# A change to a kernel

A Trainium2 kernel in Tile. Each change is traced through the code before it is run; then its result is given, and at the end why.

## The inputs

From the reference program:

~~~python
D_MODEL = 1024
BATCH = 1
SEQ = 512
DEPTH = 2
MIX_WIDTH = D_MODEL // 2
N_BRANCH = 3
A_HEAD_DIM = 64
A_HEADS = MIX_WIDTH // A_HEAD_DIM
A_WIDTH = A_HEADS * A_HEAD_DIM
A_RANK_W = 64
A_RANK_A = 64
A_RANK_G = 128
A_GN_EPS = 64e-5
B_KEY_DIM = 128
B_VAL_DIM = 128
B_HEADS = MIX_WIDTH // B_VAL_DIM
B_WIDTH = B_HEADS * B_VAL_DIM
B_CHUNK = 64
C_HEAD_DIM = 64
C_HEADS = MIX_WIDTH // C_HEAD_DIM
C_KV_HEADS = 2
C_WIDTH = C_HEADS * C_HEAD_DIM
IDX_HEADS = 4
IDX_DIM = C_HEAD_DIM
TOPK_MAX = 256
Q_BLOCK = 128
ROPE_THETA = 10000.0
D_FF = 2816
CONV_WIDTH = 3
NORM_EPS = 1e-6
A_COLS = 3 * A_WIDTH + A_RANK_W + A_RANK_A + A_RANK_G
B_COLS = 4 * B_WIDTH
C_COLS = C_WIDTH + 2 * C_KV_HEADS * C_HEAD_DIM + IDX_HEADS * IDX_DIM + IDX_DIM + IDX_HEADS
GATE_COLS = N_BRANCH * D_MODEL
IN_COLS = A_COLS + B_COLS + C_COLS + GATE_COLS
kernel_name = 'hybrid_rwkv7_hgrn2_dsa_block'
F32 = jnp.float32
_drawn_inputs = setup_inputs
def setup_inputs(seed: int = 0) -> dict:
    key = jax.random.key(seed)
    ks = iter(jax.random.split(key, 32))
    def nrm(shape, scale):
        return jax.random.normal(next(ks), shape, F32) * scale
    def uni(shape, lo, hi):
        return jax.random.uniform(next(ks), shape, F32, lo, hi)
    f2 = 2 * D_FF
    return {
        'x': nrm((BATCH, SEQ, D_MODEL), 1.0),
        'norm_mix_g': 1.0 + nrm((DEPTH, D_MODEL), 0.02),
        'w_in': nrm((DEPTH, D_MODEL, IN_COLS), D_MODEL ** -0.5),
        'a_mu': uni((DEPTH, A_COLS), 0.0, 1.0),
        'a_w0': uni((DEPTH, A_WIDTH), -5.0, 0.0),
        'a_w_up': nrm((DEPTH, A_RANK_W, A_WIDTH), 0.5 * A_RANK_W ** -0.5),
        'a_a0': nrm((DEPTH, A_WIDTH), 0.5),
        'a_a_up': nrm((DEPTH, A_RANK_A, A_WIDTH), 0.5 * A_RANK_A ** -0.5),
        'a_g_up': nrm((DEPTH, A_RANK_G, A_WIDTH), A_RANK_G ** -0.5),
        'a_k_k': 0.85 + nrm((DEPTH, A_WIDTH), 0.05),
        'a_k_a': 1.0 + nrm((DEPTH, A_WIDTH), 0.05),
        'a_r_k': nrm((DEPTH, A_HEADS, A_HEAD_DIM), 0.1),
        'a_gn_g': 1.0 + nrm((DEPTH, A_WIDTH), 0.02),
        'a_gn_b': nrm((DEPTH, A_WIDTH), 0.02),
        'b_lb_logits': nrm((DEPTH, B_HEADS * B_KEY_DIM), 1.0),
        'b_gn_g': 1.0 + nrm((DEPTH, B_WIDTH), 0.02),
        'w_branch': nrm((DEPTH, N_BRANCH, MIX_WIDTH, D_MODEL), MIX_WIDTH ** -0.5),
        'w_o': nrm((DEPTH, D_MODEL, D_MODEL), D_MODEL ** -0.5),
        'norm_ffn_g': 1.0 + nrm((DEPTH, D_MODEL), 0.02),
        'w_up': nrm((DEPTH, D_MODEL, f2), D_MODEL ** -0.5),
        'conv_w': nrm((DEPTH, CONV_WIDTH, f2), CONV_WIDTH ** -0.5),
        'conv_b': nrm((DEPTH, f2), 0.02),
        'w_down': nrm((DEPTH, D_FF, D_MODEL), D_FF ** -0.5),
        'norm_final_g': 1.0 + nrm((D_MODEL,), 0.02),
    }
def setup_inputs(seed=0):
    import zlib
    import numpy as np
    out = dict(_drawn_inputs(seed))
    spreads = {}
    factors = {'a_w_up': 3.794,
     'a_k_k': 3.387,
     'a_gn_g': 5.715,
     'a_gn_b': 5.148,
     'b_gn_g': 5.258,
     'norm_final_g': 8.461,
     'norm_ffn_g': 5.02,
     'conv_b': 4.824}
    for name, (base, spread) in spreads.items():
        noise = np.random.default_rng([zlib.crc32(name.encode()), seed]).standard_normal(out[name].shape)
        drawn = base * np.exp(spread * noise) if base else spread * noise
        out[name] = __import__('jax').numpy.asarray(drawn.astype(out[name].dtype))
    for name, factor in factors.items():
        out[name] = (out[name] * factor).astype(out[name].dtype)
    return out
~~~

## The kernel

This version passes the check below. Parts that the changes do not touch are left out, as marked.

~~~python
import math
from contextlib import ExitStack, contextmanager
import numpy as np
import concourse.bass as bass
import concourse.tile as tile
from concourse import mybir
from concourse._compat import with_exitstack
F32 = mybir.dt.float32
F32R = mybir.dt.float32r
I32 = mybir.dt.int32
AF = mybir.ActivationFunctionType
ALU = mybir.AluOpType
PSUM = bass.MemoryType.PSUM
P = 128
D = 1024
T = 512
KT = D // P
DEPTH = 2
MW = 512
D_FF = 2816
NF = D_FF // P
A0, B0, C0, G0 = 0, 1792, 3840, 4932
NORM_EPS = 1e-6
A_GN_EPS = 64e-5
CH = 64
NCH = T // CH
NEG = -1e30
FILL = -3e38
SENT = -3.3e38
TOPK = 128
NT, NRAW, NHL, NRT = 46, 3, 5, 3
class Meter:
    def __init__(self, engine):
        self.engine, self.t, self.slack = engine, 0.0, 0.0
    def matmul(self, out, lhsT, rhs, **kw):
        m, n = (math.prod(a.shape[1:]) for a in (lhsT, rhs))
        if rhs.dtype == F32R:
            cost = max(n, 256) / 2400
        else:
            cost = max(n / 600, 0.2 if m > 64 else 0.025)
        self.t += cost
        self.slack += cost * max(0.0, 1.0 - lhsT.shape[0] * m / 8192)
        return self.engine.matmul(out, lhsT, rhs, **kw)
    def transpose(self, *args, **kw):
        self.t += 0.11
        return self.engine.transpose(*args, **kw)
# ... lines 47 to 50 left out
    def step(gen):
        t0, s0 = meter.t, meter.slack
        try:
            wait = next(gen)
        except StopIteration:
            wait = None
        return meter.t - t0, meter.slack - s0, wait
# ... lines 58 to 93 left out
BURST = 0.3
def shape_constants():
    p = np.arange(P)
    cols, parts = {}, []
    def add(name, a):
        a = np.ascontiguousarray(a, np.float32).reshape(P, -1)
        cols[name] = (sum(x.shape[1] for x in parts), a.shape[1])
        parts.append(a)
# ... lines 102 to 123 left out
    rope = np.stack([cos[p % 32], np.where(p[:, None] % 64 < 32, -1.0, 1.0) * sin[p % 32]])
    return np.concatenate(parts, 1), cols, np.ascontiguousarray(rope, np.float32)
CONST, CCOL, ROPE = shape_constants()
CHEAD = CCOL["headsum"][0]
VEC, CONV = {}, 4 * 2 * NF
def _vec_cols():
    at = 0
    for name, n in (("norm_mix_g", 8), ("a_mu", 14), ("a_w0", 4), ("a_a0", 4), ("a_k_k", 4), ("a_k_a", 4),
                    ("a_r_k", 4), ("a_gn_g", 4), ("a_gn_b", 4), ("lb0", 4), ("lb1", 4), ("b_gn_g", 4),
                    ("norm_ffn_g", 8), ("norm_final_g", 8)):
        VEC[name] = (at, n)
        at += n
    return at
NVEC = _vec_cols()
def lay_vectors(g):
    cols = []
    for lay in range(DEPTH):
        rows = {"lb0": g["b_lb_logits"][0], "lb1": g["b_lb_logits"][lay], "norm_final_g": g["norm_final_g"]}
        for name in VEC:
            v = rows[name] if name in rows else g[name][lay]
            cols.append(v.reshape(-1, P).T)
        for j in range(3):
            cols.append(g["conv_w"][lay, j].reshape(-1, P).T)
        cols.append(g["conv_b"][lay].reshape(-1, P).T)
    return np.ascontiguousarray(np.concatenate(cols, 1))
@with_exitstack
def tile_hybrid_trunk(ctx: ExitStack, tc: tile.TileContext, x, vectors, w_in, a_w_up, a_a_up, a_g_up, w_branch, w_o,
# ... lines 151 to 153 left out
    cp = ctx.enter_context(tc.tile_pool(name="cp", bufs=1))
    hp = ctx.enter_context(tc.tile_pool(name="hp", bufs=1))
    wp = ctx.enter_context(tc.tile_pool(name="wp", bufs=2))
    mm = ctx.enter_context(tc.tile_pool(name="mm", bufs=2, space=PSUM))
    lx = [ctx.enter_context(tc.tile_pool(name=f"lx{i}", bufs=3, space=PSUM)) for i in range(2)]
# ... lines 159 to 161 left out
    def prio(kind):
        at[now[-1]] = tc.cur_priority
        now.append(kind)
        tc.cur_priority = at[kind]
        try:
            yield
        finally:
            at[now.pop()] = tc.cur_priority
            tc.cur_priority = at[now[-1]]
    def bank():
        return mm.tile([P, T], F32, name="acc")
    def lane_bank(i):
        return lambda: lx[i].tile([P, T], F32, name=f"lane{i}")
    mbank = lane_bank(0)
    headsel = None
    def tap(name, ap, lo=None):
        if taps and name in taps:
            nc.sync.dma_start(taps[name], ap)
    cst = cp.tile([P, CONST.shape[1]], F32, name="cst")
    vct = cp.tile([P, vectors.shape[1]], F32, name="vct")
    act.dma_start(vct, vectors)
    act.dma_start(cst[:, :CHEAD], consts[:, :CHEAD])
    def cc(name):
        o, n = CCOL[name]
        return cst[:, o:o + n]
# ... lines 187 to 189 left out
    mk = cp.tile([P, 5, 32], I32, name="upmask")
    def row_tiles(tag, dt=F32):
        return [hp.tile([P, T], dt, name=f"{tag}{k}") for k in range(KT)]
# ... lines 193 to 196 left out
    pbd = [cp.tile([P, 4, P], F32, name=f"pbd{i}") for i in range(2)]
    for t_ in pbd:
        pool.memset(t_, 0.0)
    def rsqrt(y, t, x):
        dve.tensor_scalar(y.bitcast(I32), x.bitcast(I32), 1, None, op0=ALU.logical_shift_right)
        dve.tensor_scalar(y.bitcast(I32), y.bitcast(I32), -1, 0x5f3759df, op0=ALU.mult, op1=ALU.add)
        for _ in range(3):
            dve.tensor_mul(t, y, y)
            dve.scalar_tensor_tensor(t, t, -0.5, x, op0=ALU.mult, op1=ALU.mult)
            dve.scalar_tensor_tensor(y, t, 1.5, y, op0=ALU.add, op1=ALU.mult)
    def group_sums(ps, sq, sel, n):
        for w in range(4):
            pe.matmul(ps[:, n * w:n * w + n], sq[:, w * P:(w + 1) * P], sel, start=True, stop=True)
    def spread(ps, y, n):
        m = P // n
        for w in range(4):
            for i in range(n):
                pe.matmul(ps[m * i:m * i + m, w * P:(w + 1) * P], y[:, n * w + i:n * w + i + 1].to_broadcast([P, m]),
                          ident, start=True, stop=True)
    def split(hi, lo, src, eng=None):
        act.copy(hi, src)
        (eng or pool).tensor_sub(lo, src, hi.bitcast(F32))
    ahead = []
    def wload(src):
        if ahead:
            return ahead.pop(0)
        kk, n = src.shape[0] // P, src.shape[1]
        per = max(512 // n, 1)
        parts = []
        with prio("feed"):
            raw = wp.tile([P, 1024], F32, name="wraw", bufs=NRAW)
            vr = raw[:, :kk * n].rearrange("p (k n) -> p k n", n=n)
            nc.sync.dma_start(vr, src.rearrange("(k p) n -> p k n", p=P))
            for k0 in range(0, kk, per):
                k1 = min(k0 + per, kk)
                hi = wp.tile([P, 512], F32R, name="whi", bufs=NHL)
                lo = wp.tile([P, 512], F32R, name="wlo", bufs=NHL)
                vh, vl = (t_[:, :(k1 - k0) * n].rearrange("p (k n) -> p k n", n=n) for t_ in (hi, lo))
                split(vh, vl, vr[:, k0:k1])
                parts += [(vh[:, k], vl[:, k]) for k in range(k1 - k0)]
        return parts
    def big(ps, src, xh, xl, k0=0, first=True, last=True, c0=0, w=None):
        w = w or wload(src)
        n = ps.shape[0]
        for k, (wh, wl) in enumerate(w):
            pe.matmul(ps, wh[:, c0:c0 + n], xh[k0 + k], start=first and k == 0, stop=False)
            pe.matmul(ps, wh[:, c0:c0 + n], xl[k0 + k], start=False, stop=False)
            pe.matmul(ps, wl[:, c0:c0 + n], xh[k0 + k], start=False, stop=last and k == len(w) - 1)
            yield 0.0
    vecs = []
    for lay in range(depth):
        o = lay * (NVEC + CONV)
        vecs.append((vct[:, o:o + NVEC], vct[:, o + NVEC:o + NVEC + CONV].rearrange("p (a b) -> p a b", a=4),
                     cp.tile([P, 64], F32, name=f"vex{lay}")))
    def col(lay, name, i=0):
        o, _ = VEC[name]
        return vecs[lay][0][:, o + i:o + i + 1]
    EX = {}
# ... lines 255 to 257 left out
    def ex(lay, name, i=0):
        o, _ = EX[name]
        return vecs[lay][2][:, o + i:o + i + 1]
    def derive(lay):
        v, _, e = vecs[lay]
        def vv(name):
            o, n = VEC[name]
            return v[:, o:o + n]
        def ee(name):
            o, n = EX[name]
            return e[:, o:o + n]
# ... lines 269 to 274 left out
        if lay > 0:
            d = cp.tile([P, 12], F32, name=f"lbt{lay}")
# ... lines 277 to 284 left out
    for lay in range(depth):
        derive(lay)
    class Norm:
        def __init__(self, pool_, lay, name, hh=None, hl=None):
            self.pool, self.lay, self.name, self.hh, self.hl = pool_, lay, name, hh, hl
            self.acc = pool_.tile([P, T], F32, name="nacc", bufs=1)
        def take(self, k):
            g = col(self.lay, self.name, k)
            act.activation(self.hh[k], h[k], AF.Copy, scale=g)
            dve.scalar_tensor_tensor(self.hl[k], h[k], g, self.hh[k].bitcast(F32), op0=ALU.mult, op1=ALU.subtract)
            self.square(k)
        def square(self, k):
            if k == 0:
                act.activation(self.acc, h[k], AF.Square)
            else:
                sq = self.pool.tile([P, T], F32, name="nsq", bufs=2)
                act.activation(sq, h[k], AF.Square)
                dve.tensor_add(self.acc, self.acc, sq)
        def rows(self):
            rb = cp.tile([P, T], F32, name="nrb")
            ss = mbank()
            group_sums(ss, self.acc, ones[:, 0:1], 1)
            st = self.pool.tile([P, 12], F32, name="nst", bufs=1)
            ms, tt, y1 = (st[:, 4 * i:4 * i + 4] for i in range(3))
            dve.tensor_scalar(ms, ss[:, 0:4], 1.0 / D, NORM_EPS, op0=ALU.mult, op1=ALU.add)
            rsqrt(y1, tt, ms)
            ps = mbank()
            spread(ps, y1, 1)
            dve.tensor_copy(rb, ps)
            self.rb = rb
        def scaled(self, k, u):
            dve.scalar_tensor_tensor(u, h[k], col(self.lay, self.name, k), self.rb, op0=ALU.mult, op1=ALU.mult)
    feed = dict(left=0, src=None, rb=None, tmp=None, then=None, side=None, bank=None)
    def late_bank():
        n = [0]
        def take():
            n[0] += 1
            return bank() if n[0] < 3 else lane_bank(1)()
        return take
    def gates(lay, n, dst):
        g0 = G0 + n * D
        for d in range(KT):
            ps = bank()
            yield from big(ps, w_in[lay, :, g0 + d * P:g0 + d * P + P], uh, ul)
            t_ = rp.tile([P, T], F32, name="rt", bufs=NRT)
            with prio("feed"):
                act.activation(t_, ps, AF.Tanh, scale=0.5)
            act.dma_start(dst[d], t_)
    def merge(lay, n, ys, th, mg, done=None):
# ... lines 334 to 337 left out
        for half in range(4):
            w = wload(w_branch[lay, n, :, half * 256:(half + 1) * 256])
            for j in range(2):
                d = half * 2 + j
                t_ = mg[d] if n == 2 else rp.tile([P, T], F32, name="rt", bufs=NRT)
# ... lines 343 to 352 left out
                with prio("feed"):
# ... lines 354 to 356 left out
                    if done:
                        done(d)
    def project(src, use):
        nonlocal uh, ul
        late = feed["left"] > 0
        ps = feed["bank"]() if late else bank()
        n = src.shape[1]
        ps = ps if n == P else ps[:n]
        if late:
            yield from big(ps, src, *feed["src"])
            feed["left"] -= 1
        else:
            yield from big(ps, src, uh, ul)
        with prio("feed"):
            if late:
                t_ = feed["tmp"]()
                dve.tensor_mul(t_, ps, feed["rb"])
                ps = t_
            r = use(ps)
        if late:
            feed["side"](feed["left"])
            if feed["left"] == 0:
                uh, ul = feed["then"]()
        return r
    def project_c(lay, st):
        hs = row_tiles("h", F32R)
        st.update(q=hs, kh=[t2(f"kh{i}", F32R) for i in range(2)], kl=[t2(f"kl{i}", F32R) for i in range(2)],
                  qi=[t2(f"ci{i}") for i in range(2)], kid=t2("cki"), vn=t2("cvn"),
                  win=mp.tile([P, 4, 4], F32, name="win"))
        cos, sin = t2("cos"), t2("sin")
        act.dma_start(cos, rope_cs[0])
        act.dma_start(sin, rope_cs[1])
        kid, win = st["kid"], st["win"]
        every, lo_, hi_ = slice(0, P), slice(0, 64), slice(64, P)
        c0 = C0
        def rope(ps, n, outs):
            ts = rp.tile([P, T], F32, name="rt", bufs=NRT)
            act.copy(ts[:n], ps[:n])
            tw = rp.tile([P, T], F32, name="rt", bufs=NRT)
            for b in range(n // 32):
                act.dma_start(tw[32 * (b ^ 1):32 * (b ^ 1) + 32], ts[32 * b:32 * b + 32])
            a = rp.tile([P, T], F32, name="ra")
            pool.tensor_mul(a[:n], ts[:n], cos[:n])
            dve.tensor_mul(tw[:n], tw[:n], sin[:n])
            for dst, r in outs:
                dve.tensor_add(dst, a[r], tw[r])
        def keys(ps):
            kd = [t2("kd") for _ in range(2)]
            rope(ps, P, [(kd[0][0:64], lo_), (kd[0][64:P], lo_), (kd[1][0:64], hi_), (kd[1][64:P], hi_)])
            for i in range(2):
                split(st["kh"][i], st["kl"][i], kd[i])
        def queries(j):
            def use(ps):
                qf = t2("qf")
                rope(ps, P, [(qf, every)])
                a, b = st["q"][2 * j], st["q"][2 * j + 1]
                act.copy(a[lo_], qf[lo_])
                pool.tensor_sub(a[hi_], qf[lo_], a[lo_].bitcast(F32))
                act.copy(b[hi_], qf[hi_])
                pool.tensor_sub(b[lo_], qf[hi_], b[hi_].bitcast(F32))
            return use
        def index_keys(ps):
            act.activation(wis[64:68], ps[64:68], AF.Copy, scale=0.0625)
            rope(ps, 64, [(kid[0:64], lo_), (kid[64:P], lo_)])
        wis, vt = t2("wis"), t2("vt")
        def cols(o, n=P):
            return w_in[lay, :, c0 + o:c0 + o + n]
        for j in range(2):
            yield from project(cols(768 + P * j), lambda ps: rope(ps, P, [(st["qi"][j], every)]))
        yield from project(cols(1024, 68), index_keys)
        yield from project(cols(640), lambda ps: act.copy(vt, ps))
        pw = bank()
        for tb in range(4):
            pe.transpose(pw[:, 4 * tb:4 * tb + 4], wis[64:68, tb * P:(tb + 1) * P], ident[64:68, 64:68])
        with prio("feed"):
            dve.tensor_copy(win, pw[:, 0:16].rearrange("p (b c) -> p b c", b=4))
        yield 0.0
        yield from project(cols(512), keys)
        pv = bank()
        for tb in range(4):
            pe.transpose(pv[:, tb * P:(tb + 1) * P], vt[:, tb * P:(tb + 1) * P], ident)
        with prio("feed"):
            dve.tensor_copy(st["vn"], pv)
        yield 0.0
        for j in range(4):
            yield from project(cols(P * j), queries(j))
    def select(st, tb, cbank):
        qi, kid, win = st["qi"], st["kid"], st["win"]
        S = P * (tb + 1)
        sc = t2("sc")
        for ih in range(4):
            b = 64 * (ih % 2)
            ps = cbank()
            pe.matmul(ps[:, :S], qi[ih // 2][b:b + 64, tb * P:(tb + 1) * P], kid[b:b + 64, :S], start=True, stop=True)
            rl = t2("rl")
            act.activation(rl[:, :S], ps[:, :S], AF.Relu)
            wc = win[:, tb, ih:ih + 1]
            if ih == 0:
                dve.tensor_scalar_mul(sc[:, :S], rl[:, :S], wc)
            else:
                dve.scalar_tensor_tensor(sc[:, :S], rl[:, :S], wc, sc[:, :S], op0=ALU.mult, op1=ALU.add)
            yield 0.8
        dve.tensor_add(sc[:, S - P:S], sc[:, S - P:S], cc("causal_fill"))
        m8 = mp.tile([P, 8], F32, name="m8")
        for _ in range(TOPK // 8):
            dve.max(m8, sc[:, :S])
            dve.match_replace(sc[:, :S], m8, sc[:, :S], SENT)
            yield S * 2.1e-3 + 0.3
        dve.tensor_scalar(sc[:, :S], sc[:, :S], SENT, NEG, op0=ALU.not_equal, op1=ALU.mult)
        st["bias", tb] = sc
    def attend(st, tb, lbank, y):
        q, kh, kl = st["q"], st["kh"], st["kl"]
        vn = st["vn"].rearrange("p (b c) -> p b c", b=4)
        if tb == 0:
            y.update({i: t2(f"yc{i}") for i in range(4)})
        bias = st["bias", tb] if tb else cc("causal_neg")
        S = P * (tb + 1)
        c_ = slice(tb * P, (tb + 1) * P)
        for kv in range(2):
            pr = [t2("pr") for g in range(4)]
            for g in range(4):
                hd = 4 * kv + g
# ... lines 479 to 482 left out
                st_ = mp.tile([P, 4], F32, name="cst", bufs=4)
# ... lines 484 to 493 left out
            def values(sb):
                for par in range(2):
                    pe.matmul(yp[64 * par:64 * par + 64, :256], vn[:, sb, kv * 64:kv * 64 + 64],
                              pts[sb][:, par * 256:par * 256 + 256], start=(sb == 0), stop=(sb == tb))
            for sb in range(tb + 1):
                pt = lbank()
                for g in range(4):
                    pe.transpose(pt[:, ((g % 2) * 2 + g // 2) * P:((g % 2) * 2 + g // 2 + 1) * P],
                                 pr[g][:, sb * P:(sb + 1) * P], ident)
                pts.append(t2("pts"))
                act.copy(pts[sb], pt)
                yield 0.4
                if sb:
                    values(sb - 1)
                    yield 0.3
            yield 0.6
            values(tb)
            for i in range(2):
                act.copy(y[2 * kv + i][:, c_], yp[:, i * P:(i + 1) * P])
        if tb == 3:
            tap("yc", y[0])
        yield 0.5
    DC = -math.exp(-0.5)
    def shift_mix(lay, mt, dst):
        def use(ps):
            act.activation(dst, ps, AF.Copy, scale=ex(lay, "omu", mt))
            dve.scalar_tensor_tensor(dst[:, 1:], ps[:, :T - 1], col(lay, "a_mu", mt), dst[:, 1:], op0=ALU.mult,
                                     op1=ALU.add)
        return use
    def common_a(lay, st):
        wa, gd = t2("wa"), t2("gd")
        for j, dst in enumerate((wa, gd)):
            yield from project(w_in[lay, :, A0 + 1536 + P * j:A0 + 1664 + P * j], shift_mix(lay, 12 + j, dst))
        act.activation(wa[0:64], wa[0:64], AF.Tanh)
        act.activation(gd, gd, AF.Tanh, scale=0.5)
        dve.tensor_scalar(gd, gd, 0.5, 0.5, op0=ALU.mult, op1=ALU.add)
        st["com"] = (wa, gd)
    def project_a(lay, pr, st):
        ts = []
        for i, nm in enumerate("rkv"):
            c0 = A0 + 512 * i + P * pr
            ts.append(t2(f"a{nm}"))
            yield from project(w_in[lay, :, c0:c0 + P], shift_mix(lay, 4 * i + pr, ts[-1]))
        st["rkv", pr] = ts
    def pair_a(lay, pr, st, lane, mbank, y):
        s2 = t2
        cbank = mbank
        r, k, v = st["rkv", pr]
        wa, gd = st["com"]
        c_ = slice(pr * P, (pr + 1) * P)
        wup = mp.tile([P, 2, P], F32, name="wug", bufs=2)
        with prio("feed"):
            act.dma_start(wup[0:64, 0], a_w_up[lay, :, c_])
            act.dma_start(wup[64:P, 0], a_a_up[lay, :, c_])
            act.dma_start(wup[:, 1], a_g_up[lay, :, c_])
        def ch(t):
            return t.rearrange("p (c t) -> p c t", t=CH)
        zw = mbank()
        pe.matmul(zw, wup[0:64, 0], wa[0:64], start=True, stop=True)
        ld = s2("ld")
        act.activation(ld, zw, AF.Tanh, bias=ex(lay, "w0h", pr), scale=0.5)
        dve.tensor_scalar(ld, ld, 0.5 * DC, 0.5 * DC, op0=ALU.mult, op1=ALU.add)
        cum = s2("cum")
        reset = s2("reset")
        pool.memset(reset, 1.0)
        pool.memset(ch(reset)[:, :, 0:1], 0.0)
        dve.tensor_tensor_scan(cum, reset, ld, 0.0, ALU.mult, ALU.add)
        za = mbank()
        pe.matmul(za, wup[64:P, 0], wa[64:P], start=True, stop=True)
        th = s2("ath")
        act.activation(th, za, AF.Tanh, bias=ex(lay, "a0h", pr), scale=0.5)
        gam = mp.tile([P, NCH, CH + 1], F32, name=f"gam{lane}")
        pool.memset(gam[:, :, 0:1], 1.0)
        act.activation(gam[:, :, 1:], ch(cum), AF.Exp)
        ig = s2("ig")
        act.activation(ig, cum, AF.Exp, scale=-1.0)
        yield 0.7
        sq = s2("asq")
        act.activation(sq, k, AF.Square, scale=col(lay, "a_k_k", pr))
        ks = mbank()
        group_sums(ks, sq, headsel, 2)
        rs = mp.tile([P, 24], F32, name=f"ars{lane}")
# ... lines 576 to 579 left out
        spread(kb, rs[:, 8:16], 2)
        kkn = s2("kkn")
        dve.scalar_tensor_tensor(kkn, k, col(lay, "a_k_k", pr), kb, op0=ALU.mult, op1=ALU.mult)
        km = s2("km")
        dve.tensor_scalar(km, th, ex(lay, "kah", pr), ex(lay, "okah", pr), op0=ALU.mult, op1=ALU.add)
        dve.tensor_mul(km, km, k)
        dve.tensor_scalar(th, th, 0.5, 0.5, op0=ALU.mult, op1=ALU.add)
        yield 3.0
        AR = [s2("AR").rearrange("p (c a t) -> p c a t", a=2, t=CH) for _ in range(2)]
        BK = [s2("BK").rearrange("p (c a t) -> p c a t", a=2, t=CH) for _ in range(2)]
# ... lines 590 to 600 left out
        def AR_(rows, c):
            return AR[c // 4][rows, c % 4]
        def BK_(rows, c):
            return BK[c // 4][rows, c % 4]
        def pack(name, n):
            p_ = s2(name).rearrange("p (n c t) -> p n c t", n=2, t=32)
            return [p_[:, i] for i in range(n)]
        (N, U), (Tt, X) = pack("NU", 2), pack("TX", 2)
        L21 = mp.tile([P, NCH, 32], F32, name=f"L21{lane}")
        def half_bank():
            return mbank()[:, :P].rearrange("p (c t) -> p c t", t=32)
        def bc(name):
            return cc(name).unsqueeze(1).to_broadcast([P, 4, 32])
        def quad(fn, n):
            for c in range(4):
                for q in range(4):
                    fn(c, q, slice(32 * q, 32 * q + 32))
                if c % 2:
                    yield n if c == 3 else 0.0
        def sub(q):
            return slice(64 * (q // 2), 64 * (q // 2) + 64), slice(32 * (q % 2), 32 * (q % 2) + 32)
# ... lines 622 to 624 left out
            def f(c, q, o):
                rows, sb = sub(q)
                pe.matmul(pn[o, c], BK[g][rows, c, 0, sb], AR[g][rows, c, 0, sb], start=True, stop=True,
                          tile_position=(rows.start, o.start))
# ... lines 629 to 645 left out
        VV = [s2("VV").rearrange("p (c d) -> p c d", c=4) for _ in range(2)]
        BKn = [s2("BKn").rearrange("p (c d) -> p c d", c=4) for _ in range(2)]
        for g in range(2):
            pv = cbank()
            for c in range(4):
                pe.matmul(pv[64:P, c * P:(c + 1) * P], v[:, (4 * g + c) * CH:(4 * g + c + 1) * CH], cc("center"),
                          start=True, stop=True)
            act.copy(VV[g][64:P], pv[64:P].rearrange("p (c d) -> p c d", c=4))
            pb = cbank()
            for c in range(4):
                pe.transpose(pb[:, c * P:(c + 1) * P], BK[g][:, c].rearrange("p a t -> p (a t)"), ident)
            act.copy(BKn[g], pb.rearrange("p (c d) -> p c d", c=4))
            yield 0.2
        Gs = [[s2("Gs").rearrange("p (c d) -> p c d", c=4) for _ in range(2)] for _ in range(2)]
        gmask = cc("gmask").unsqueeze(1).to_broadcast([P, 4, P])
        for hd in range(2):
            rows = slice(64 * hd, 64 * hd + 64)
            for g in range(2):
                pg = cbank()
                for c in range(4):
                    pe.matmul(pg[:, c * P:(c + 1) * P], BK[g][rows, c].rearrange("p a t -> p (a t)"),
                              AR[g][rows, c].rearrange("p a t -> p (a t)"), start=True, stop=True)
                dve.tensor_mul(Gs[hd][g], pg.rearrange("p (c d) -> p c d", c=4), gmask)
                yield 0.2
        bv = s2("bv")
        dve.scalar_tensor_tensor(bv, r, col(lay, "a_r_k", pr), km, op0=ALU.mult, op1=ALU.mult)
        def late_parts():
            bs = cbank()
            pe.matmul(bs, cc("headsum"), bv, start=True, stop=True)
            dve.tensor_mul(bv, bs, v)
            yield
            pk = cbank()
            for c in range(NCH):
                for hd in range(2):
                    rows = slice(64 * hd, 64 * hd + 64)
                    pe.matmul(pk[rows, c * CH:(c + 1) * CH], Gs[hd][c // 4][64:P, c % 4, 0:64],
                              VV[c // 4][64:P, c % 4, rows], start=True, stop=True)
            act.copy(LV, ch(pk))
            yield
        LV = s2("LV").rearrange("p (c t) -> p c t", t=CH)
        parts = late_parts()
        for m in (2, 4, 8, 16):
            for g in range(2):
                cg = slice(4 * g, 4 * g + 4)
                px = half_bank()
                yield from quad(lambda c, q, o: pe.matmul(px[o, c], N[o, 4 * g + c], Tt[o, 4 * g + c], start=True,
                                                          stop=True, tile_position=(o.start, o.start)), 0.3 * g)
                dve.tensor_mul(X[:, cg], px, bc(f"low{m}"))
            for g in range(2):
                cg = slice(4 * g, 4 * g + 4)
                pt = half_bank()
                yield from quad(lambda c, q, o: pe.matmul(pt[o, c], U[o, 4 * g + c], X[o, 4 * g + c], start=True,
                                                          stop=True, tile_position=(o.start, o.start)), 0.6 * g)
                dve.tensor_add(Tt[:, cg], Tt[:, cg], pt)
# ... lines 700 to 724 left out
        SS = s2("SS").rearrange("p (c t) -> p c t", t=CH)
        for c in range(NCH):
# ... lines 727 to 730 left out
            else:
# ... lines 732 to 735 left out
                p1s = mp.tile([P, CH], F32, name=f"p1s{lane}")
# ... lines 737 to 747 left out
            if c < NCH - 1:
# ... lines 749 to 755 left out
                else:
                    Sg = mp.tile([P, CH], F32, name=f"Sg{lane}")
# ... lines 758 to 760 left out
        Y = [mbank()[:, :256].rearrange("p (b d) -> p b d", d=64) for _ in range(2)]
        for c in range(NCH):
            o = slice(64 * (c % 2), 64 * (c % 2) + 64)
            for hd in range(2):
                rows = slice(64 * hd, 64 * hd + 64)
                if c > 0:
                    pe.matmul(Y[hd][o, c // 2], AR_(rows, c)[:, 1], SS[rows, c], start=True, stop=False)
                pe.matmul(Y[hd][o, c // 2], Gs[hd][c // 4][:, c % 4, 64:P], VV[c // 4][:, c % 4, rows], start=c == 0,
                          stop=True)
            if c % 2:
                yield 0.0 if c < 7 else 4.5
        rs = mp.tile([P, 24], F32, name=f"ars{lane}")
        sq = s2("asq").rearrange("p (h b d) -> p h b d", h=2, d=64)
        yn = s2("yn").rearrange("p (b d) -> p b d", d=P)
        for hd in range(2):
            act.activation(sq[:, hd], Y[hd], AF.Square)
# ... lines 777 to 783 left out
        for b in range(4):
            pe.transpose(yp[:, b * P:(b + 1) * P], yn[:, b], ident)
        yt = s2("yt")
        dve.tensor_scalar(yt, yp, col(lay, "a_gn_g", pr), col(lay, "a_gn_b", pr), op0=ALU.mult, op1=ALU.add)
        pool.tensor_add(yt, yt, bv)
        gps = mbank()
        pe.matmul(gps, wup[:, 1], gd, start=True, stop=True)
        dve.tensor_mul(yt, yt, gps)
        act.dma_start(y[pr], yt)
        tap(f"ya{pr}", yt)
        yield 0.5
    def project_b(lay, hd, st):
        def cols(i):
            return w_in[lay, :, B0 + 512 * i + P * hd:B0 + 512 * i + P * hd + P]
        q, g, vi = t2("bq"), t2("bg"), t2("bvi")
        F, k = t2("bF"), t2("bk")
        def silu(ps):
            act.activation(g, ps, AF.Tanh, scale=0.5)
            dve.scalar_tensor_tensor(g, g, 1.0, ps, op0=ALU.add, op1=ALU.mult)
        def values(ps):
            act.copy(vt, ps)
        vt = t2("vt")
        yield from project(cols(2), values)
        yield from project(cols(1), lambda ps: gate_b(lay, hd, ps, F, k))
        yield from project(cols(0), lambda ps: act.copy(q, ps))
        pv = bank()
        for tb in range(4):
            pe.transpose(pv[:, tb * P:(tb + 1) * P], vt[:, tb * P:(tb + 1) * P], ident)
        with prio("feed"):
            dve.tensor_copy(vi, pv)
        yield 0.0
        yield from project(cols(3), silu)
        st["b", hd] = (q, F, k, g, vi.rearrange("p (b c) -> p b c", b=4))
    def gate_b(lay, hd, ps, F, k):
        sp = rp.tile([P, T], F32, name="ra")
# ... lines 819 to 821 left out
        dve.scalar_tensor_tensor(F, ps, 0.0, sp, op0=ALU.min, op1=ALU.subtract)
        dve.scalar_tensor_tensor(k, ps, 0.0, sp, op0=ALU.max, op1=ALU.add)
# ... lines 824 to 832 left out
    def head_b(lay, hd, st, lane, mbank, y):
        q, F, k, g, vi = st["b", hd]
        s2, cbank = t2, mbank
        pb = pbd[lane]
        def acc32(lhs, rhs):
            ps = mbank()
            for w in range(16):
                o = slice(32 * (w % 4), 32 * (w % 4) + 32)
                pe.matmul(ps[o, 32 * (w // 4):32 * (w // 4) + 32], lhs[:, 32 * w:32 * w + 32],
                          rhs[:, 32 * w:32 * w + 32], start=True, stop=True, tile_position=(0, o.start))
            return ps[:, :P].rearrange("p (w t) -> p w t", t=32)
        d32 = mp.tile([P, 4, 32], F32, name=f"d32{lane}")
        dve.tensor_mul(d32, acc32(k, q), cc("eye32").unsqueeze(1).to_broadcast([P, 4, 32]))
        off1 = off2 = None
        for lv in range(9):
            m = 1 << lv
            nb = T // (2 * m)
            def lu(t):
                tv = t.rearrange("p (b u m) -> p b u m", u=2, m=m)
                return tv[:, :, 0], tv[:, :, 1]
# ... lines 853 to 856 left out
            X, E = s2("bX"), s2("bE")
# ... lines 858 to 904 left out
        ops = cbank()
        def pv(w, sb, scores, first=False, last=False):
            pe.matmul(ops[:, w * P:(w + 1) * P], scores, vi[:, sb], start=first, stop=last)
        for w in range(4):
# ... lines 909 to 916 left out
        rs = mp.tile([P, 12], F32, name=f"brs{lane}")
# ... lines 918 to 932 left out
    def ffn_up(lay, fw, hh, hl, hidden):
        cw = vecs[lay][1]
        def conv(ps, j):
            c = fw.tile([P, T], F32, name="fc", bufs=6)
            act.activation(c, ps, AF.Identity, bias=cw[:, 3, j:j + 1], scale=cw[:, 2, j:j + 1])
            dve.scalar_tensor_tensor(c[:, 1:], ps[:, :T - 1], cw[:, 1, j:j + 1], c[:, 1:], op0=ALU.mult, op1=ALU.add)
            dve.scalar_tensor_tensor(c[:, 2:], ps[:, :T - 2], cw[:, 0, j:j + 1], c[:, 2:], op0=ALU.mult, op1=ALU.add)
            return c
        for jb in range(NF):
            cg = drain(project(w_up[lay, :, jb * P:jb * P + P], lambda ps: conv(ps, jb)))
            act.activation(cg, cg, AF.Silu)
            o = D_FF + jb * P
            cv = drain(project(w_up[lay, :, o:o + P], lambda ps: conv(ps, NF + jb)))
            dve.tensor_mul(cv, cv, cg)
            hh[jb], hl[jb] = hidden(jb)
            split(hh[jb], hl[jb], cv)
    def ffn_down(lay, hh, hl, done):
        for d in range(KT):
            ps = bank()
            for k0, k1 in ((0, 8), (8, 16), (16, NF)):
                drain(big(ps, w_down[lay, k0 * P:k1 * P, d * P:d * P + P], hh, hl, k0=k0, first=k0 == 0,
                          last=k1 == NF))
            dve.tensor_add(h[d], h[d], ps)
            done(d)
    headsel = cc("headsum").rearrange("p (h d) -> p h d", h=2)[:, :, 0]
    def drain(gen):
        while True:
            try:
                next(gen)
            except StopIteration as e:
                return e.value
    def tapped(name):
        if taps and lay == 0 and name in taps:
            for k in range(KT):
                nc.sync.dma_start(taps[name][:, k], h[k])
    uh, ul = row_tiles("uh", F32R), row_tiles("ul", F32R)
    with tc.tile_pool(name="n0", bufs=1) as n0:
# ... lines 970 to 973 left out
            nrm = Norm(n0, 0, "norm_mix_g", uh, ul)
            for k in range(KT):
                nrm.take(k)
            nrm.rows()
            ahead += [first, wload(w_in[0, :, A0 + 1536 + P:A0 + 1536 + 2 * P])]
            nc.sync.dma_start(cst[:, CHEAD:], consts[:, CHEAD:])
        for i, m in enumerate((1, 2, 4, 8, 16)):
            dve.tensor_copy(mk[:, i], cc(f"up{m}"))
            upmask[m] = mk[:, i]
    for lay in range(depth):
        with ExitStack() as ls:
            mp = ls.enter_context(tc.tile_pool(name="mp", bufs=1))
            rp = ls.enter_context(tc.tile_pool(name="rp", bufs=1))
            def t2(name, dt=F32):
                return mp.tile([P, T], dt, name=name, tag="t", bufs=NT)
            for k in range(KT):
                act.dma_start(hold[k], h[k])
            us = [t2("us") for _ in range(KT)]
            def side(left, us=us):
                for k in {4: range(0, 2), 3: range(2, 4), 2: range(4, 6), 1: range(6, 8)}.get(left, ()):
                    nrm.scaled(k, us[k])
            def resplit(us=us):
                a, b = row_tiles("uh", F32R), row_tiles("ul", F32R)
                for k in range(KT):
                    split(a[k], b[k], us[k], dve)
                return a, b
            feed.update(left=5, src=(uh, ul), rb=nrm.rb, tmp=lambda: t2("late"), then=resplit, side=side,
                        bank=late_bank())
            st, ys = {}, {0: y_out[0], 1: y_out[1], 2: {}}
            mg = []
            def pair_tiles():
                return [t2(f"yh{i}", F32R) for i in range(4)], [t2(f"yl{i}", F32R) for i in range(4)]
            def ysplit(n):
                def make():
                    yh, yl = pair_tiles()
                    for i in range(4):
                        y = ys[n][i]
                        if n < 2:
                            y = t2("yr")
                            act.dma_start(y, ys[n][i])
                        split(yh[i], yl[i], y)
                    return yh, yl
                return make
            def halve(k):
                if k == 0:
                    st["m"] = row_tiles("uh", F32R), row_tiles("ul", F32R)
                mh, ml = (t_[k] for t_ in st["m"])
                act.activation(mh, mg[k], AF.Copy, scale=0.5)
                dve.scalar_tensor_tensor(ml, mg[k], 0.5, mh.bitcast(F32), op0=ALU.mult, op1=ALU.subtract)
# ... lines 1023 to 1043 left out
        with ExitStack() as fs:
            fb = fs.enter_context(tc.tile_pool(name="fb", bufs=1))
            fw = fs.enter_context(tc.tile_pool(name="fw", bufs=2))
            def hidden(j):
                return fb.tile([P, T], F32R, name=f"hh{j}"), fb.tile([P, T], F32R, name=f"hl{j}")
# ... lines 1049 to 1062 left out
            def side(left):
                for k in {3: range(0, 2), 2: range(2, 5), 1: range(5, 8)}.get(left, ()):
                    u = fw.tile([P, T], F32, name="fu", bufs=2)
                    nrm.scaled(k, u)
                    split(uh[k], ul[k], u)
            feed.update(left=4, src=(gh, gl), rb=nrm.rb, tmp=lambda: fw.tile([P, T], F32, name="fc", bufs=6),
# ... lines 1069 to 1081 left out
    with tc.tile_pool(name="op", bufs=1) as op:
        for k in range(KT):
            u = op.tile([P, T], F32, name=f"o{k}")
            nrm.scaled(k, u)
            (nc.sync if k % 2 else act).dma_start(out[k], u)
_INS = ["x", "vectors", "w_in", "a_w_up", "a_a_up", "a_g_up", "w_branch", "w_o", "w_up", "w_down", "consts", "rope"]
def layouts(inputs):
    g = {name: np.asarray(a) for name, a in inputs.items()}
    g["x"] = np.ascontiguousarray(g["x"][0].T).reshape(KT, P, T)
    g["vectors"] = lay_vectors(g)
    g["consts"], g["rope"] = CONST, ROPE
    return {name: np.ascontiguousarray(g[name]) for name in _INS}
def kernel(**inputs):
# ... lines 1095 to 1098 left out
    for name, a in layouts(inputs).items():
        arrays[f"in_{name}_dram"] = a
        args.append(nc.dram_tensor(f"in_{name}_dram", a.shape, mybir.dt.from_np(a.dtype), kind="ExternalInput").ap())
    args.append(nc.dram_tensor("out_dram", (KT, P, T), F32, kind="ExternalOutput").ap())
# ... lines 1103 to 1107 left out
~~~

## The check

Each version is built for the chip and then run in the instruction-level simulator with its race detector on. The run must end, and the outputs must be finite and agree with the reference within bounds. A version can fail by a data race, a semaphore race, a deadlock, NaN or inf, wrong values, a read of memory that it has not written, or a refusal by the build. The simulator fills memory that was never written with NaN and refuses most reads of bytes that still belong to an earlier tile. Tile gives a tile its slot at its first write; tiles of one tag take their slots in the order in which the code first writes them, while other ready work may be reordered; a deadlock over slots is found when the kernel is built. The race detector takes semaphore waits and drains, with what follows from them, as order. Queue order serves between TensorE's matmuls and transposes, except in the row-tile case below; on another engine it does not order a compute instruction's write after an earlier compute instruction's read, whatever the distance. It also counts as data races, when nothing orders them, two engines on one PSUM bank and 32-partition quadrant, reads included; two matmuls from different row tiles of one tiling mode into one bank and quadrant; and two Pool instructions in which different Q7 cores both read or both write the same 16 partitions, the cores being counted from each operand's start partition. A wait on an engine's compute instruction covers its earlier compute instructions. Most reads of SBUF or PSUM bytes last written under another tensor's name are refused, padding included.

## Change 1, to the kernel above

~~~diff
--- before.py
+++ after.py
@@ -28,7 +28,7 @@
 FILL = -3e38
 SENT = -3.3e38
 TOPK = 128
-NT, NRAW, NHL, NRT = 46, 3, 5, 3
+NT, NRAW, NHL, NRT = 44, 3, 5, 3
 class Meter:
     def __init__(self, engine):
         self.engine, self.t, self.slack = engine, 0.0, 0.0
@@ -381,12 +381,12 @@
     def project_c(lay, st):
         hs = row_tiles("h", F32R)
         st.update(q=hs, kh=[t2(f"kh{i}", F32R) for i in range(2)], kl=[t2(f"kl{i}", F32R) for i in range(2)],
-                  qi=[t2(f"ci{i}") for i in range(2)], kid=t2("cki"), vn=t2("cvn"),
+                  qi=[t2(f"ci{i}", F32R) for i in range(4)], kih=t2("kih", F32R), kil=t2("kil", F32R), vn=t2("cvn"),
                   win=mp.tile([P, 4, 4], F32, name="win"))
         cos, sin = t2("cos"), t2("sin")
         act.dma_start(cos, rope_cs[0])
         act.dma_start(sin, rope_cs[1])
-        kid, win = st["kid"], st["win"]
+        win = st["win"]
         every, lo_, hi_ = slice(0, P), slice(0, 64), slice(64, P)
         c0 = C0
         def rope(ps, n, outs):
@@ -405,11 +405,11 @@
             rope(ps, P, [(kd[0][0:64], lo_), (kd[0][64:P], lo_), (kd[1][0:64], hi_), (kd[1][64:P], hi_)])
             for i in range(2):
                 split(st["kh"][i], st["kl"][i], kd[i])
-        def queries(j):
+        def queries(dst, j):
             def use(ps):
                 qf = t2("qf")
                 rope(ps, P, [(qf, every)])
-                a, b = st["q"][2 * j], st["q"][2 * j + 1]
+                a, b = st[dst][2 * j], st[dst][2 * j + 1]
                 act.copy(a[lo_], qf[lo_])
                 pool.tensor_sub(a[hi_], qf[lo_], a[lo_].bitcast(F32))
                 act.copy(b[hi_], qf[hi_])
@@ -417,12 +417,14 @@
             return use
         def index_keys(ps):
             act.activation(wis[64:68], ps[64:68], AF.Copy, scale=0.0625)
+            kid = t2("cki")
             rope(ps, 64, [(kid[0:64], lo_), (kid[64:P], lo_)])
+            split(st["kih"], st["kil"], kid)
         wis, vt = t2("wis"), t2("vt")
         def cols(o, n=P):
             return w_in[lay, :, c0 + o:c0 + o + n]
         for j in range(2):
-            yield from project(cols(768 + P * j), lambda ps: rope(ps, P, [(st["qi"][j], every)]))
+            yield from project(cols(768 + P * j), queries("qi", j))
         yield from project(cols(1024, 68), index_keys)
         yield from project(cols(640), lambda ps: act.copy(vt, ps))
         pw = bank()
@@ -439,15 +441,17 @@
             dve.tensor_copy(st["vn"], pv)
         yield 0.0
         for j in range(4):
-            yield from project(cols(P * j), queries(j))
+            yield from project(cols(P * j), queries("q", j))
     def select(st, tb, cbank):
-        qi, kid, win = st["qi"], st["kid"], st["win"]
+        qi, kih, kil, win = st["qi"], st["kih"], st["kil"], st["win"]
+        c_ = slice(tb * P, (tb + 1) * P)
         S = P * (tb + 1)
         sc = t2("sc")
         for ih in range(4):
             b = 64 * (ih % 2)
             ps = cbank()
-            pe.matmul(ps[:, :S], qi[ih // 2][b:b + 64, tb * P:(tb + 1) * P], kid[b:b + 64, :S], start=True, stop=True)
+            pe.matmul(ps[:, :S], qi[ih][:, c_], kih[:, :S], start=True, stop=False)
+            pe.matmul(ps[:, :S], qi[ih][b:b + 64, c_], kil[b:b + 64, :S], start=False, stop=True)
             rl = t2("rl")
             act.activation(rl[:, :S], ps[:, :S], AF.Relu)
             wc = win[:, tb, ih:ih + 1]
@@ -522,12 +526,18 @@
         return use
     def common_a(lay, st):
         wa, gd = t2("wa"), t2("gd")
+        ws, as_, gh, gl = (t2(n, F32R) for n in ("ws", "as", "gh", "gl"))
         for j, dst in enumerate((wa, gd)):
             yield from project(w_in[lay, :, A0 + 1536 + P * j:A0 + 1664 + P * j], shift_mix(lay, 12 + j, dst))
         act.activation(wa[0:64], wa[0:64], AF.Tanh)
         act.activation(gd, gd, AF.Tanh, scale=0.5)
         dve.tensor_scalar(gd, gd, 0.5, 0.5, op0=ALU.mult, op1=ALU.add)
-        st["com"] = (wa, gd)
+        split(gh, gl, gd)
+        act.copy(ws[0:64], wa[0:64])
+        pool.tensor_sub(ws[64:P], wa[0:64], ws[0:64].bitcast(F32))
+        act.copy(as_[64:P], wa[64:P])
+        pool.tensor_sub(as_[0:64], wa[64:P], as_[64:P].bitcast(F32))
+        st["com"] = (ws, as_, gh, gl)
     def project_a(lay, pr, st):
         ts = []
         for i, nm in enumerate("rkv"):
@@ -539,17 +549,21 @@
         s2 = t2
         cbank = mbank
         r, k, v = st["rkv", pr]
-        wa, gd = st["com"]
+        ws, as_, gh, gl = st["com"]
         c_ = slice(pr * P, (pr + 1) * P)
-        wup = mp.tile([P, 2, P], F32, name="wug", bufs=2)
+        wup = mp.tile([P, 3, P], F32, name="wug")
+        wuh, wul = mp.tile([P, 3, P], F32R, name="wuh", bufs=2), mp.tile([P, 3, P], F32R, name="wul", bufs=2)
         with prio("feed"):
-            act.dma_start(wup[0:64, 0], a_w_up[lay, :, c_])
-            act.dma_start(wup[64:P, 0], a_a_up[lay, :, c_])
-            act.dma_start(wup[:, 1], a_g_up[lay, :, c_])
+            for i, w in enumerate((a_w_up, a_a_up)):
+                act.dma_start(wup[0:64, i], w[lay, :, c_])
+                act.dma_start(wup[64:P, i], w[lay, :, c_])
+            act.dma_start(wup[:, 2], a_g_up[lay, :, c_])
+            split(wuh, wul, wup)
         def ch(t):
             return t.rearrange("p (c t) -> p c t", t=CH)
         zw = mbank()
-        pe.matmul(zw, wup[0:64, 0], wa[0:64], start=True, stop=True)
+        pe.matmul(zw, wuh[:, 0], ws, start=True, stop=False)
+        pe.matmul(zw, wul[0:64, 0], ws[0:64], start=False, stop=True)
         ld = s2("ld")
         act.activation(ld, zw, AF.Tanh, bias=ex(lay, "w0h", pr), scale=0.5)
         dve.tensor_scalar(ld, ld, 0.5 * DC, 0.5 * DC, op0=ALU.mult, op1=ALU.add)
@@ -559,7 +573,8 @@
         pool.memset(ch(reset)[:, :, 0:1], 0.0)
         dve.tensor_tensor_scan(cum, reset, ld, 0.0, ALU.mult, ALU.add)
         za = mbank()
-        pe.matmul(za, wup[64:P, 0], wa[64:P], start=True, stop=True)
+        pe.matmul(za, wuh[:, 1], as_, start=True, stop=False)
+        pe.matmul(za, wul[64:P, 1], as_[64:P], start=False, stop=True)
         th = s2("ath")
         act.activation(th, za, AF.Tanh, bias=ex(lay, "a0h", pr), scale=0.5)
         gam = mp.tile([P, NCH, CH + 1], F32, name=f"gam{lane}")
@@ -669,9 +684,12 @@
                 yield 0.2
         bv = s2("bv")
         dve.scalar_tensor_tensor(bv, r, col(lay, "a_r_k", pr), km, op0=ALU.mult, op1=ALU.mult)
+        bvh, bvl = s2("bvh", F32R), s2("bvl", F32R)
+        split(bvh, bvl, bv)
         def late_parts():
             bs = cbank()
-            pe.matmul(bs, cc("headsum"), bv, start=True, stop=True)
+            pe.matmul(bs, headsum, bvh, start=True, stop=False)
+            pe.matmul(bs, headsum, bvl, start=False, stop=True)
             dve.tensor_mul(bv, bs, v)
             yield
             pk = cbank()
@@ -787,7 +805,9 @@
         dve.tensor_scalar(yt, yp, col(lay, "a_gn_g", pr), col(lay, "a_gn_b", pr), op0=ALU.mult, op1=ALU.add)
         pool.tensor_add(yt, yt, bv)
         gps = mbank()
-        pe.matmul(gps, wup[:, 1], gd, start=True, stop=True)
+        pe.matmul(gps, wuh[:, 2], gh, start=True, stop=False)
+        pe.matmul(gps, wuh[:, 2], gl, start=False, stop=False)
+        pe.matmul(gps, wul[:, 2], gh, start=False, stop=True)
         dve.tensor_mul(yt, yt, gps)
         act.dma_start(y[pr], yt)
         tap(f"ya{pr}", yt)
@@ -954,6 +974,8 @@
                           last=k1 == NF))
             dve.tensor_add(h[d], h[d], ps)
             done(d)
+    headsum = cp.tile([P, P], F32R, name="hsum")
+    act.copy(headsum, cc("headsum"))
     headsel = cc("headsum").rearrange("p (h d) -> p h d", h=2)[:, :, 0]
     def drain(gen):
         while True:
~~~

### Trace

1. Hunks in order.
- `NT` 46 to 44: slots of tag "t" in `mp` (2048 B each).
- `project_c`: `qi` becomes four F32R tiles. `kid` in `st` is replaced by F32R `kih`, `kil`. `queries` takes a destination key. `index_keys` allocates a short-lived "cki" and splits it.
- `select`: one fp32 matmul becomes two F32R ones in the same `cbank()` tile.
- `common_a`: four new F32R tiles `ws`, `as_`, `gh`, `gl`; `st["com"]` holds these.
- `pair_a`: `wup` grows to [P,3,P] with one buffer; new `wuh`, `wul` with two each. `zw`, `za` and `gps` become groups of F32R matmuls. `bv` is split into `bvh`, `bvl`, and the `bs` matmul uses `headsum`.
- Main body: new cp tile "hsum", filled by `act.copy(headsum, cc("headsum"))` just before the `headsel` line.

2. Index queries. `queries("qi", j)` for j=0 writes `a = qi[0]`, `b = qi[1]`; for j=1, `qi[2]` and `qi[3]`. `a[lo_]` holds the rounded head 2j, `a[hi_]` its remainder. `b[hi_]` holds the rounded head 2j+1, `b[lo_]` its remainder. All 128 rows of each are written. In `select`, ih=0 gives b=0 and ih=3 gives b=64. `qi[ih][:, c_]` against `kih`, whose halves are equal because `rope` writes `kid[0:64]` and `kid[64:P]` from the same rows, gives (qh+ql)·kh. The second matmul on rows b:b+64 adds qh·kl. Only ql·kl is missing, which is tiny. Does a stale `kid` remain in use? `select` unpacks `kih, kil`, so no printed line does.

3. PSUM flags in `select`: the first matmul has start=True, the second start=False, both on `ps[:, :S]`, with S=512 for tb=3. All rows of the bank are covered by the first, so bits are set on the same columns. The operands have 128 rows, then 64 rows. Are these two row tiles of one mode? One spans the full array and the other is a 64-row tile, hence not one tiling mode. They complete in program order on TensorE.

4. `common_a`. `act.copy(ws[0:64], wa[0:64])`, then `pool.tensor_sub(ws[64:P], wa[0:64], ws[0:64]...)`: rows 0:64 hold the rounded value and 64:128 the remainder. `as_` mirrors this from `wa[64:P]`. Do two Pool instructions cross cores on the same partitions? The first reads `wa[0:64]` and writes `ws[64:P]`; the second reads `wa[64:P]` and writes `as_[0:64]`. Their reads share no partitions, and neither do their writes. Both operands are in SBUF, as Pool requires. `gh`, `gl` come from the final `gd`, after its affine.

5. `pair_a` weights. The i loop writes `wup[0:64, i]` and `wup[64:P, i]` for i=0,1, and `wup[:, 2]` gets the rank-128 matrix. All three columns are written before `split(wuh, wul, wup)`. `zw`: `wuh[:,0]` with `ws` gives wh·(hi+lo), then `wul[0:64,0]` with `ws[0:64]` adds wl·hi. `za`: `wuh[:,1]` with `as_`; the rounded half sits in rows 64:P, and `wul[64:P,1]` with `as_[64:P]` matches. `gps` is hi·hi, hi·lo, lo·hi with one start and one stop. These values are right. `wup` with one buffer is last read by the split, so a second lane only waits for that; `wuh` and `wul` live to `gps` with two buffers, the number `wup` had before.

6. Slots and space. Persistent "t" growth: `project_c` holds qi +2 and keys +1, so +3. `common_a` holds four instead of two, so +2. NT falls by 2. Per-lane `bvh` and `bvl` end at the `bs` matmul. Whether 44 slots suffice depends on the schedule in `interleave`, which is left out, so no cycle can be shown. Bytes per partition: NT −4096; wug from 2048 to 1536; wuh and wul 6144; hsum 512; net +2048. The `cst` width and several tiles are left out, so the total cannot be formed.

7. `headsum`: who writes `cc("headsum")` before it is read? `cc` returns `cst[:, o:o + n]`, with `o = CCOL["headsum"][0]`, and `CHEAD = CCOL["headsum"][0]`. The early load is `act.dma_start(cst[:, :CHEAD], consts[:, :CHEAD])`, which stops exactly one column before headsum. The rest arrives in `nc.sync.dma_start(cst[:, CHEAD:], consts[:, CHEAD:])`, and that line stands inside the `n0` block, after `nrm.rows()` and the `ahead +=` line. The new `act.copy(headsum, cc("headsum"))` stands before `uh, ul = row_tiles(...)`, which precedes the `n0` block.

8. Could the scheduler move the copy behind the DMA? Dependencies follow the order in which the code issues accesses. A read issued first and a write issued later make the write wait for the read, so the DMA into `cst[:, CHEAD:]` is held behind the copy. The old neighbour line, `headsel = cc("headsum").rearrange(...)`, only builds a view. Its reads occur in `pair_a`, after the load, and the same was true of the removed matmul with `cc("headsum")`. The copy is a real instruction.

9. Could other bytes be there? `cst` is the first tile of pool cp, with bufs=1, and the two printed loads are its only printed writers. The early one gives the tile its slot but covers only columns below CHEAD. Columns from CHEAD on therefore hold the NaN fill when ScalarE reads all 128 of them. This does not depend on timing. Left unchecked, hsum would carry NaN into `bs`, then `bv`, `yt` and the output.

10. `late_parts` otherwise: `bs` is a full [P,T] group of two F32R matmuls, hi then lo, with start on the first. `bvh` and `bvl` are written by the split before. `dve.tensor_mul(bv, bs, v)` overwrites `bv` after the split has read it, which is a tracked dependency.

11. Weighing. A slot cycle or an overflow of space would come earlier, at build, but neither follows from the printed lines. The read of `cst[:, CHEAD:CHEAD+128]` before its load is certain on every schedule and comes near the start of the run. NaN further on is its consequence. The forecast is a failure by a read of memory never written.

Verdict before the run: it reads memory that it has not written, or goes out of bounds (chance of passing: 4 in 100).

### Result

The version read memory that it had not written, or went out of bounds.

~~~text
RuntimeError: Attempt to read data for sbuf tensor cst_73 (id: 6) accessed memory that's uninitialized
~~~

## Trying a fix

Steps 7 to 9 found this fault. Tensor `cst_73` (id 6) in the message is their `cst`, uninitialized from `CHEAD` on. Only the copy's place is wrong, so it moves behind the `cst[:, CHEAD:]` load, next to the `upmask` copies; the `hsum` tile stays.

~~~diff
--- before.py
+++ after.py
@@ -976,5 +976,4 @@
             done(d)
     headsum = cp.tile([P, P], F32R, name="hsum")
-    act.copy(headsum, cc("headsum"))
     headsel = cc("headsum").rearrange("p (h d) -> p h d", h=2)[:, :, 0]
     def drain(gen):
@@ -1003,4 +1002,5 @@
             dve.tensor_copy(mk[:, i], cc(f"up{m}"))
             upmask[m] = mk[:, i]
+        act.copy(headsum, cc("headsum"))
     for lay in range(depth):
         with ExitStack() as ls:
~~~

Issued after the load, the copy becomes a tracked read of loaded columns, and every use of `headsum` in `late_parts` comes later. The failing version already got through the build, so its slots and space held; the move adds no tile but may shift the schedule slightly. What remains is a race or wrong values that the early stop hid. The 64-row matmuls and Pool subtractions follow patterns of the passing kernel, so a pass is likely. Chance of passing: 88 in 100.

The patched version passed the check.

The pass confirms that the misplaced copy was the fault and that 44 slots and the new tiles fit; the patched version was not run on a chip. The patch cures the fault, since the columns are now loaded before the copy reads them. It gives up no part of the change, only the early place of the copy. Directly after the `cst[:, CHEAD:]` load the copy would also be issued behind its write.

## Why change 1 failed

The code itself decides this case: a range of a tile must be written by an instruction issued earlier than its reader, because Tile draws its dependencies in the order of issue. Before the change, `headsel` at that place was only a view, and its reads, like the `bs` matmul's, were issued in `pair_a`, after the load. A chip would be harmed (not run): the copy would take whatever SBUF held, and `headsum` would corrupt `bs`, `bv` and the output.

The trace in hindsight. Step 7 decided it, by setting the bound `CHEAD` of the early load against the place of the new copy; step 8 closed the escape through reordering, and step 9 showed no other printed writer. The recount agrees with step 6: −4096 − 512 + 6144 + 512 = +2048 bytes, and +3 and +2 lasting slots. That step left slots and space open because `interleave` and several tiles are left out. The patched version keeps `NT` at 44 and all the new tiles, so both fit and no slot cycle arises. It also passes with the value splits of steps 2 to 5 and 10 unchanged.

To carry over. When a change adds or moves an instruction that reads part of a tile, check which writes cover the part it reads and whether they are issued before that instruction; building a view reads nothing.
